# A change to a kernel

A Trainium2 kernel in raw Bass. Each change is traced through the code before it is run; then its result is given, and at the end why.

## The inputs

From the reference program:

~~~python
D_MODEL = 1024
BATCH = 1
SEQ = 1024
DEPTH = 1
MIX_W = D_MODEL
M_HEADS = 4
M_HEAD_DIM = MIX_W // (2 * M_HEADS)
M_W = M_HEADS * M_HEAD_DIM
M_CHUNK = 128
CONV_K = 5
N_GATE = 4 * M_HEADS
A_HEADS = 4
A_V_DIM = (MIX_W - M_W) // A_HEADS
A_NOPE = A_V_DIM
A_ROPE = A_NOPE // 2
A_W = A_HEADS * A_V_DIM
Q_LORA = 3 * D_MODEL // 8
KV_LORA = D_MODEL // 4
ROPE_BASE = 10000.0
Q_BLOCK = 128
N_GROUPS = 4
EXP_PER_GROUP = 8
N_EXPERTS = N_GROUPS * EXP_PER_GROUP
TOP_K = 2
D_EXPERT = D_MODEL // 2
MOE_BLOCK = 128
POS_OFFSET_MAX = 1024
LN_EPS = 1e-5
RMS_EPS = 1e-6
IN_SIZES = (M_W, M_W, M_W, M_W, N_GATE, Q_LORA, KV_LORA, A_ROPE)
N_IN = 4 * M_W + N_GATE + Q_LORA + KV_LORA + A_ROPE
kernel_name = 'hymba_mlstm_mla_hmoe_deepnorm_encoder'
_drawn_inputs = setup_inputs
def setup_inputs(seed: int = 0) -> dict:
    key = jax.random.key(seed)
    ks = iter(jax.random.split(key, 48))
    f32 = jnp.float32
    L, D = DEPTH, D_MODEL
    beta = (8.0 * DEPTH) ** -0.25
    def nrm(shape, scale):
        return scale * jax.random.normal(next(ks), shape, f32)
    x = nrm((BATCH, SEQ, D), 1.0)
    c = nrm((BATCH, D), 1.0)
    positions = (jnp.arange(SEQ, dtype=jnp.int32)[None, :]
                 + jax.random.randint(next(ks), (BATCH, 1), 0, POS_OFFSET_MAX, dtype=jnp.int32))
    fb = jnp.linspace(3.0, 6.0, M_HEADS, dtype=f32)
    zb = jnp.zeros((M_HEADS,), f32)
    gate_base = jnp.stack([zb, fb, zb, fb])
    return {
        'x': x,
        'c': c,
        'positions': positions,
        'w_ada': nrm((L, D, 6 * D), 0.5 * D ** -0.5),
        'b_ada': nrm((L, 6 * D), 0.02),
        'w_in': nrm((L, D, N_IN), D ** -0.5),
        'conv_w': nrm((L, CONV_K, 2 * M_W), CONV_K ** -0.5),
        'conv_b': nrm((L, 2 * M_W), 0.02),
        'gate_b': gate_base[None] + nrm((L, 4, M_HEADS), 0.1),
        'mh_norm_g': 1.0 + nrm((L, M_W), 0.02),
        'q_norm_g': 1.0 + nrm((L, Q_LORA), 0.02),
        'kv_norm_g': 1.0 + nrm((L, KV_LORA), 0.02),
        'w_uq': nrm((L, Q_LORA, A_HEADS * (A_NOPE + A_ROPE)), Q_LORA ** -0.5),
        'w_ukv': nrm((L, KV_LORA, A_HEADS * (A_NOPE + A_V_DIM)), KV_LORA ** -0.5),
        'attn_norm_g': 1.0 + nrm((L, A_W), 0.02),
        'w_out': nrm((L, MIX_W, D), beta * MIX_W ** -0.5),
        'ln1_g': 1.0 + nrm((L, D), 0.02),
        'ln1_b': nrm((L, D), 0.02),
        'w_rg': nrm((L, D, N_GROUPS), D ** -0.5),
        'b_rg': nrm((L, N_GROUPS), 0.01),
        'w_re': nrm((L, D, N_EXPERTS), D ** -0.5),
        'b_re': nrm((L, N_EXPERTS), 0.01),
        'w_gate': nrm((L, N_EXPERTS, D, D_EXPERT), D ** -0.5),
        'w_up': nrm((L, N_EXPERTS, D, D_EXPERT), D ** -0.5),
        'w_down': nrm((L, N_EXPERTS, D_EXPERT, D), beta * D_EXPERT ** -0.5),
        'ln2_g': 1.0 + nrm((L, D), 0.02),
        'ln2_b': nrm((L, D), 0.02),
    }
def setup_inputs(seed=0):
    import zlib
    import numpy as np
    out = dict(_drawn_inputs(seed))
    spreads = {}
    factors = {'conv_b': 8.0,
     'mh_norm_g': 22.0,
     'q_norm_g': 8.0,
     'kv_norm_g': 4.097,
     'attn_norm_g': 14.253,
     'b_rg': 8.0,
     'b_re': 5.828,
     'ln2_g': 7.73,
     'ln2_b': 7.83}
    for name, (base, spread) in spreads.items():
        noise = np.random.default_rng([zlib.crc32(name.encode()), seed]).standard_normal(out[name].shape)
        drawn = base * np.exp(spread * noise) if base else spread * noise
        out[name] = jnp.asarray(drawn.astype(out[name].dtype))
    for name, factor in factors.items():
        out[name] = (out[name] * factor).astype(out[name].dtype)
    return out
~~~

## The kernel

This version passes the check below. Parts that the changes do not touch are left out, as marked.

~~~python
from contextlib import ExitStack, contextmanager
import numpy as np
import concourse.bass as bass
from concourse import mybir
F32 = mybir.dt.float32
I32 = mybir.dt.int32
ALU = mybir.AluOpType
ACT = mybir.ActivationFunctionType
AX = mybir.AxisListType.X
P = 128
D = 1024
T = 1024
TT = T // P
KD = D // P
H = 4
HD = 128
QL, KVL, RO = 384, 256, 64
NTOK = 1744
E, EG, NG = 32, 8, 4
FE = 512
# ... lines 21 to 27 left out
EARLY = 2 * D // 512
# ... lines 29 to 35 left out
PC = 256
C_ID, C_UFW, C_UBW, C_E127, C_E0, C_ONE, C_MFW, C_MBW, C_US = (i * P for i in range(9))
C_SUM = 9 * P
# ... lines 39 to 66 left out
        self.eng, self.sem, self.n, self.off = eng, sem, 0, 0
    def link(self, ins):
        ins.then_inc(self.sem, 1)
        self.n += 1
        self.eng.wait_ge(self.sem, self.off + self.n if self.n else self.off)
# ... lines 72 to 87 left out
class Kernel:
    def __init__(self, nc, ins, out):
        self.nc, self.i, self.out = nc, ins, out
        self.ctx = ExitStack()
        self.live = []
        self.scratch_dram()
    def sb(self, name, shape, dt=F32, ctx=None):
        return (ctx or self.ctx).enter_context(self.nc.sbuf_tensor(name, shape, dt))
# ... lines 96 to 105 stand in the diff
        self.x1d = d("x1_rows", (T, D))
        self.ybuf = d("expert_rows", (2 * T, D))
        self.md = d("m_rows_by_head", (2, H, T))
        self.ad, self.bd = d("a_rows_by_head", (2 * H * T,)), d("log_f_sums", (2 * TT * H,))
    def build(self):
        nc = self.nc
        with self.ctx:
            self.ps = self.ctx.enter_context(nc.psum_tensor("ps", [P, 8, 512], F32))
            self.cst = self.sb("cst", [P, C_END])
            self.gate2 = self.sb("gate2", [P, D])
            self.lg = self.sb("logits", [P, TT, NG + E])
            self.br = self.sb("b_router", [P, NG + E])
            with ExitStack() as mix:
# ... lines 119 to 124 stand in the diff
                by_tile = lambda at, n: self.lat_in[:, TT * at:TT * (at + n)].rearrange("p (t n) -> p t n", t=TT)
                self.cq, self.ckv, self.kr = by_tile(0, QL), by_tile(QL, KVL), by_tile(QL + KVL, RO)
                self.gt = self.sb("gates", [P, TT, 16], ctx=mix)
                self.uT = self.sb("uT", [P, KD, T], ctx=mix)
                with ExitStack() as up:
                    self.vaug = self.sb("vaug", [P, TT, H, HD + 1], ctx=up)
                    with ExitStack() as first:
                        self.ca = self.sb("c_act", [P, KD], ctx=up)
                        self.wt = self.sb("w_in_tok", [P, KD, NTOK], ctx=first)
                        self.s_wqk = [self.sem(f"w_qk_loaded{j}") for j in range(2)]
                        self.w_qk = self.mod[:, 2:4, :].rearrange("p j (k n) -> p j k n", k=KD)
                        self.project_tokens()
# ... lines 137 to 143 stand in the diff
                self.attention()
                self.output_projection()
            self.clear_semaphores()
# ... lines 147 to 151 left out
    def project_tokens(self):
        nc, ps, cst, mod = self.nc, self.ps, self.cst, self.mod
        s_const, s_c, s_cact, s_brow = self.sem("const_loaded"), self.sem("c_loaded"), self.sem("c_activated"), self.sem("b_ada_loaded")
        s_w = [self.sem(f"w_ada_loaded{n}") for n in range(EARLY)]
        s_mm, s_part, s_col, s_bcol, s_mod = (self.sem(n) for n in ("mod_partial", "mod_partial_copied", "mod_columns", "b_ada_turned", "mod_ready"))
# ... lines 157 to 162 left out
        s_v, s_one = self.sem("proj_dve"), self.sem("ones_col")
# ... lines 164 to 171 left out
        with ExitStack() as x, nc.Block() as block:
            cc = self.sb("c_cols", [P, KD], ctx=x)
            brow = self.sb("b_ada_rows", [32, P], ctx=x)
            part = mod[:, 4, :].rearrange("p (j n) -> p j n", j=2)
# ... lines 176 to 185 left out
            def _(sp):
                sp.dma_start(cc[:], self.i["c"].rearrange("(p k) -> p k", k=KD)).then_inc(s_c, 16)
                sp.dma_start(xs[:, 0], x_t[0]).then_inc(s_x[0], 16)
                for n in range(EARLY):
                    sp.dma_start(w[n], w_ada[:, :, n * 512:n * 512 + 512]).then_inc(s_w[n], 16)
# ... lines 191 to 201 left out
            def _(pool):
                nc.gpsimd.memset(self.vaug[:, :, :, HD:HD + 1], 1.0).then_inc(s_one, 1)
            @block.vector
            def _(dve):
# ... lines 206 to 226 left out
                def values(t):
                    dve.wait_ge(s_g[0], t + 1)
                    nc.vector.tensor_copy(self.vaug[:, t, :, 0:HD], ps[:, 2, :].rearrange("p (h d) -> p h d", h=H)).then_inc(s_e[0], 1)
# ... lines 230 to 250 left out
            def _(act):
# ... lines 252 to 254 left out
                nc.scalar.activation(ca[:], cc[:], ACT.Silu).then_inc(s_cact, 1)
                def partial(n):
                    act.wait_ge(s_mm, n + 1)
                    if n > 1:
                        act.wait_ge(s_col, n - 1)
                    nc.scalar.copy(part[:, n % 2], ps[:, 2 + n % 2, :]).then_inc(s_part, 1)
                def std(t):
                    act.wait_ge(s_var, t + 1)
                    nc.scalar.activation(ve[:, 1:2], ve[:, 0:1], ACT.Sqrt).then_inc(s_std, 1)
# ... lines 264 to 272 left out
                def latents(t):
                    act.wait_ge(s_g[3], t + 1)
                    nc.scalar.copy(self.ckv[:, t, :], ps[:, 5, 0:256])
                    nc.scalar.copy(self.kr[:, t, :], ps[:, 5, 256:320]).then_inc(s_e[3], 1)
# ... lines 277 to 289 left out
            def _(pe):
                def partial(n):
                    if n > 1:
                        pe.wait_ge(s_part, n - 1)
                    pe.wait_ge(s_w[n], 16)
                    for k in range(KD):
                        j = 32 * (k % 4)
                        mm = nc.tensor.matmul(ps[j:j + 32, 2 + n % 2, :], ca[:, k:k + 1].to_broadcast([P, 32]), w[n][:, k, :],
                                              start=k < 4, stop=k >= 4)
                    mm.then_inc(s_mm, 1)
                def columns(n):
                    pe.wait_ge(s_part, n + 1)
                    for c in range(4):
                        o = ps[:, 6, n * 4 + c:n * 4 + c + 1]
                        mm = nc.tensor.matmul(o, part[:, n % 2, c * P:(c + 1) * P], self.c(C_SUM, 1), start=True, stop=True)
                    mm.then_inc(s_col, 1)
                def turn(t):
# ... lines 307 to 310 left out
                    for k in range(KD):
                        mm = nc.tensor.transpose(ps[:, k // 4, (k % 4) * P:(k % 4 + 1) * P], xn[:, t % 2, k * P:(k + 1) * P], ident)
                    mm.then_inc(s_tr, 1)
                def products(t, groups):
# ... lines 315 to 317 left out
                    for g in groups:
# ... lines 319 to 323 left out
                        for k in range(KD):
                            mm = nc.tensor.matmul(ps[:, 2 + g, 0:n], self.uT[:, k, t * P:(t + 1) * P], wt[:, k, c0:c0 + n],
                                                  start=k == 0, stop=k == KD - 1)
                        mm.then_inc(s_g[g], 1)
# ... lines 328 to 345 left out
    def project_channels(self, up):
        nc, ps = self.nc, self.ps
        s_w = self.s_wqk
        s_mm = [self.sem(f"qk_product{j}") for j in range(2)]
        s_raw = [self.sem(f"qk_raw{j}") for j in range(2)]
        s_cv = [self.sem(f"qk_conv{j}") for j in range(2)]
        s_act = [self.sem(f"qk_silu{j}") for j in range(2)]
        s_cw, s_v, s_pad = self.sem("conv_w_loaded"), self.sem("conv_dve"), self.sem("conv_pad")
        s_pos, s_sq, s_ms, s_std, s_tr, s_sin = (self.sem(n) for n in ("pos_loaded", "lat_squared", "lat_var", "lat_std", "angles_reduced", "sines"))
        s_gb, s_nf, s_e, s_l, s_lf, s_b, s_a = (self.sem(n) for n in (
            "gate_b_loaded", "neg_abs_f", "exp_f", "ln_f", "log_f_ready", "b_product", "a_by_head"))
        s_at, s_atc, s_ast, s_rows, s_M, s_mst, s_mt = (self.sem(n) for n in (
            "a_turned", "a_rows_copied", "a_rows_stored", "a_rows_loaded", "M_rows_ready", "M_rows_stored", "M_tile_loaded"))
# ... lines 359 to 364 stand in the diff
        self.wg = self.sb("wg", [P, 2, TT, H], ctx=up)
        self.dec = self.sb("decay", [P, 2, TT, H], ctx=up)
        self.emm = self.sb("exp_neg_m", [P, 2, TT, H], ctx=up)
        self.mb0 = self.sb("m_spread", [P, 2, H, P], ctx=up)
        self.s_mb = [[self.sem(f"ml_m_spread{d}{j}") for j in range(2)] for d in range(2)]
        self.s_lw = [self.sem(f"w_ada_late_loaded{j}") for j in range(2)]
        self.w_late0 = self.mod[:, 0:2, :].rearrange("p a (k n) -> p (a k) n", n=PC)
        w_ada = self.i["w_ada"].rearrange("(p k) n -> p k n", k=KD)
        with ExitStack() as x, nc.Block() as block:
            w = self.w_qk
            raw = self.sb("qk_raw", [P, 2, T + 4], ctx=x)
            acc = self.sb("qk_acc", [P, 2, T], ctx=x)
            cw = self.sb("conv_w", [P, 8, 6], ctx=x)
# ... lines 378 to 389 left out
            mcol = self.sb("m_col", [P, 2, 2, TT, H], ctx=x)
            mend = self.sb("m_end", [P, 2, 2, TT, H], ctx=x)
            mg = self.gate2[:, 0:H * HD]
            flat = lambda a: a.rearrange("p d c h -> p (d c h)")
            gt5 = self.gt[:].rearrange("p c (d y h) -> p y d c h", d=2, y=2)
            qkf = self.qkT[:].rearrange("p k t -> p (k t)")
            sq = qkf[:, 0:TT * QL].rearrange("p (t n) -> p t n", t=TT)
# ... lines 397 to 403 left out
            def _(sp):
# ... lines 405 to 407 left out
                with nc.allow_non_contiguous_dma("small convolution weights"):
                    for tap in range(5):
                        sp.dma_start(cw[:, :, tap], self.i["conv_w"][tap].rearrange("(c p) -> p c", p=P)).then_inc(s_cw, 16)
                    sp.dma_start(cw[:, :, 5], self.i["conv_b"].rearrange("(c p) -> p c", p=P)).then_inc(s_cw, 16)
                sp.dma_start(mg, self.i["mh_norm_g"].partition_broadcast(P)).then_inc(s_mg, 16)
                def weights(c):
                    sp.wait_ge(s_mm[c % 2], c // 2)
                    sp.dma_start(w[:, c % 2], w_q[:, :, c * P:(c + 1) * P]).then_inc(s_w[c % 2], 16)
# ... lines 416 to 436 left out
                for d in range(2):
                    at = d * (TT - 1) * P
                    sp.dma_start(self.mb0[:, d], self.md[d][:, at:at + P].partition_broadcast(P)).then_inc(self.s_mb[d][0], 16)
                sp.dma_start(self.w_late0, w_ada[:, :, EARLY * 512:EARLY * 512 + PC]).then_inc(self.s_lw[0], 16)
            @block.gpsimd
            def _(pool):
                nc.gpsimd.memset(step[:], 0.0).then_inc(s_zero, 1)
                pool.wait_ge(s_mg, 16)
                nc.gpsimd.tensor_tensor(self.hm[:], self.hm[:], mg.unsqueeze(1).to_broadcast([P, TT, H * HD]), ALU.mult).then_inc(s_gm, 1)
                pool.wait_ge(s_gm, 1)
            @block.tensor
            def _(pe):
                m_ = nc.tensor
                def products(c):
                    j = c % 2
                    pe.wait_ge(s_w[j], 16 * (c // 2 + 1))
                    if c > 1:
                        pe.wait_ge(s_raw[j], c // 2)
                    for half in range(2):
# ... lines 456 to 462 stand in the diff
                    mm = m_.matmul(ps[:, 4, d * 32:d * 32 + 32], self.c(u), lf[:, d].rearrange("p c h -> p (c h)"), start=True, stop=True)
                mm.then_inc(s_b, 1)
                products(1)
                pe.wait_ge(s_a, 1)
                m_.matmul(ps[0:64, 5, P:P + 1], flat(lf[:]), self.c(C_ONE, 1), start=True, stop=True)
                m_.transpose(ps[0:64, 5, 0:P], ahc[:].rearrange("p d h c -> p (d h c)"), self.c(C_ID)).then_inc(s_at, 1)
# ... lines 469 to 471 left out
                m_.transpose(ps[:, 6, 0:64], mT[:], self.cst[0:64, C_ID:C_ID + 64]).then_inc(s_mc, 1)
                products(6)
                pe.wait_ge(s_mb, 1)
                for d, e in enumerate((C_E127, C_E0)):
                    mm = m_.matmul(ps[:, 7, d * 64:d * 64 + 64], self.c(e), mcol[:, :, d].rearrange("p q c h -> p q (c h)"), start=True, stop=True)
                mm.then_inc(s_mb2, 1)
                products(7)
            @block.scalar
            def _(act):
                a = nc.scalar
                a.activation(sq, self.cq[:], ACT.Square).then_inc(s_sq, 1)
                a.activation(sq2, self.ckv[:], ACT.Square).then_inc(s_sq, 1)
                act.wait_ge(s_nf, 1)
                a.activation(flat(nf[:]), flat(nf[:]), ACT.Exp).then_inc(s_e, 1)
                act.wait_ge(s_e, 1)
                a.activation(flat(nf[:]), flat(nf[:]), ACT.Ln, bias=1.0).then_inc(s_l, 1)
                act.wait_ge(s_ms, 1)
                a.activation(self.rlat[:], self.rlat[:], ACT.Sqrt).then_inc(s_std, 1)
# ... lines 490 to 509 stand in the diff
                v = nc.vector
                v.memset(raw[:, :, 0:2], 0.0).then_inc(s_pad, 1)
                v.memset(raw[:, :, T + 2:T + 4], 0.0).then_inc(s_pad, 1)
# ... lines 513 to 518 left out
                v.scalar_tensor_tensor(out=flat(nf[:]), in0=f, scalar=-1.0, in1=f, op0=ALU.mult, op1=ALU.min).then_inc(s_nf, 1)
# ... lines 520 to 533 left out
                v.scalar_tensor_tensor(out=flat(lf[:]), in0=f, scalar=0.0, in1=flat(nf[:]), op0=ALU.min, op1=ALU.subtract).then_inc(s_lf, 1)
# ... lines 535 to 538 left out
                v.tensor_scalar(self.rlat[:, 1], self.rlat[:, 1], 1.0 / KVL, RMS_EPS, ALU.mult, ALU.add).then_inc(s_ms, 1)
# ... lines 540 to 550 left out
                def convolved(c):
                    j = c % 2
                    dve.wait_ge(s_raw[j], c // 2 + 1)
                    if c > 1:
                        dve.wait_ge(s_act[j], c // 2)
                    ch.link(v.tensor_scalar(acc[:, j], raw[:, j, 0:T], cw[:, c, 0:1], cw[:, c, 5:6], ALU.mult, ALU.add))
                    for tap in range(1, 5):
                        op = v.scalar_tensor_tensor(out=acc[:, j], in0=raw[:, j, tap:tap + T], scalar=cw[:, c, tap:tap + 1],
                                                    in1=acc[:, j], op0=ALU.mult, op1=ALU.add)
                        if tap < 4:
# ... lines 561 to 566 stand in the diff
                    ch.link(v.tensor_tensor(flat(self.acol[:]), flat(g2[:, 0]), flat(bcol[:]), ALU.subtract))
                    v.tensor_copy(ahc[:], self.acol[:].rearrange("p d c h -> p d h c")).then_inc(s_a, 1)
                def turned():
# ... lines 570 to 577 left out
                def m_columns():
                    dve.wait_ge(s_mc, 1)
                    ch.link(v.tensor_copy(mcol[:, 1], ps[:, 6, 0:64].rearrange("p (d h c) -> p d c h", d=2, h=H)))
                    v.tensor_tensor(flat(mcol[:, 0]), flat(mcol[:, 1]), flat(bcol[:]), ALU.add).then_inc(s_mb, 1)
                def factors():
# ... lines 583 to 592 left out
                    op.then_inc(s_f, 1)
# ... lines 594 to 596 left out
                convolved(1)
                turned()
                convolved(2)
                convolved(3)
                maxima()
                convolved(4)
                convolved(5)
# ... lines 604 to 610 stand in the diff
        S = {n: [self.sem(f"ml_{n}{d}") for d in range(2)] for n in N}
        s_mb = self.s_mb
        s_v, s_c0 = self.sem("ml_dve"), self.sem("ml_state0")
        s_lw = self.s_lw
        s_lb = [self.sem(f"b_ada_late_loaded{r}") for r in range(4)]
# ... lines 616 to 621 stand in the diff
            mb = [self.mb0, mb1]
            cst8 = sb("Caug", [P, 2, H, HD + 1])
            den = sb("den", [P, 2, H])
            hn = HD + 1
            w_late = [self.w_late0, sb("w_ada_late", [P, KD, PC])[:]]
            part = sb("late_partial", [P, PC])
            late_rows = [self.mod[:, 2, :], self.mod[:, 3, :], self.mod[:, 4, :], self.gate2[:]]
            late = lambda n: late_rows[n // 4][:, n % 4 * PC:(n % 4 + 1) * PC]
            HALVES = [(i, d) for i in range(TT) for d in range(2)]
# ... lines 631 to 633 left out
            def _(sp):
                def modulation(n):
                    if n > 1:
                        sp.wait_ge(s_lp, n - 1)
                    at = EARLY * 512 + n * PC
                    sp.dma_start(w_late[n % 2], w_ada[:, :, at:at + PC]).then_inc(s_lw[n % 2], 16)
                def maxima(i, d):
                    if i > 1:
                        sp.wait_ge(S["mm"][d], i - 1)
                        sp.wait_ge(S["a"][d], i - 1)
                    sp.dma_start(mb[i % 2][:, d], self.md[d][:, cols(i, d)].partition_broadcast(P)).then_inc(s_mb[d][i % 2], 16)
# ... lines 645 to 651 left out
                maxima(*HALVES[4])
                maxima(*HALVES[5])
                for k in range(len(HALVES) - 2):
                    modulation(k + 2)
                    if k + 6 < len(HALVES):
# ... lines 657 to 662 stand in the diff
                def decays(i, d):
                    c = chunk(i, d)
                    act.wait_ge(s_mb[d][i % 2], 16 * (i // 2 + 1))
                    if i > 0:
                        act.wait_ge(S["q"][d], i)
                    for h in range(H):
                        op = a.activation(ab[:, d, h, :], mb[i % 2][:, d, h, :], ACT.Exp, bias=self.mext[:, d, c + 1, h:h + 1], scale=-1.0)
                    op.then_inc(S["a"][d], 1)
                    act.wait_ge(S["mm"][d], i + 1)
# ... lines 672 to 688 left out
                for k in range(len(HALVES)):
                    if k + 3 < len(HALVES):
                        decays(*HALVES[k + 3])
                    act.wait_ge(s_lp, k + 1)
                    if k > 0:
                        act.wait_ge(s_ls, k)
                    a.copy(part[:], ps[:, 7, 0:PC]).then_inc(s_lpc, 1)
# ... lines 696 to 698 left out
            def _(pe):
# ... lines 700 to 743 left out
                def partial(n):
# ... lines 745 to 750 left out
                    m.then_inc(s_lp, 1)
                def spread(n):
                    pe.wait_ge(s_lpc, n + 1)
                    t.matmul(ps[:, 7, PC:2 * PC], self.c(C_SUM), part[:], start=True, stop=True).then_inc(s_ls, 1)
# ... lines 755 to 770 left out
            def _(dve):
# ... lines 772 to 774 left out
                def masked(i, d):
                    dve.wait_ge(s_mb[d][i % 2], 16 * (i // 2 + 1))
                    if i > 0:
                        dve.wait_ge(S["p"][d], i)
                    v.tensor_tensor(w[:, d], mb[i % 2][:, d], self.c((C_MFW, C_MBW)[d]).unsqueeze(1).to_broadcast([P, H, P]), ALU.add).then_inc(S["mm"][d], 1)
# ... lines 780 to 789 left out
                def rows(i, d):
# ... lines 791 to 797 left out
                    v.tensor_tensor(self.hdir[:, d, c:c + 1, :].rearrange("p a (b h e) -> p (a b) h e", b=2, h=2),
                                    po[:, :, :, 0:HD], den4.to_broadcast([P, 2, 2, HD]), ALU.mult).then_inc(S["h"][d], 1)
# ... lines 800 to 822 left out
                for k, (i, d) in enumerate(HALVES):
# ... lines 824 to 829 left out
                    if k + 2 < len(HALVES):
                        weighted(*HALVES[k + 2])
                modulated(len(HALVES) - 1)
    def attention(self):
        with ExitStack() as at:
            self.latent_projections(at)
# ... lines 836 to 842 stand in the diff
        self.qnT = self.sb("qnT", [P, TT + 1, H, P], ctx=at)
        self.qrT = self.sb("qrT", [P, TT + 1, 2, P], ctx=at)
        self.knT = self.sb("knT", [P, H, T], ctx=at)
        self.krT = self.sb("krT", [P, T], ctx=at)
        self.va = self.sb("va", [P, TT, H * HD], ctx=at)
        s_cen, s_sq, s_var, s_std = (self.sem(n) for n in ("mln_centred", "mln_squared", "mln_var", "mln_std"))
# ... lines 849 to 861 stand in the diff
            tmp = self.sb("qr_tmp", [P, H, 32], ctx=x)
# ... lines 863 to 872 stand in the diff
                nc.gpsimd.memset(self.qrT[:, TT:TT + 1], 0.0)
            @block.vector
            def _(dve):
                v = nc.vector
                ch = Chain(dve, s_v)
                for s in (s_kne, s_qrot):
                    dve.sem_inc(s, 1)
                def norm(t):
# ... lines 881 to 883 left out
                    v.tensor_tensor(tn[:, QL:QL + KVL].unsqueeze(1), self.ckv[:, bass.ds(t, 1), :],
                                    self.rlat[:, 1, bass.ds(t, 1)].unsqueeze(2).to_broadcast([P, 1, KVL]), ALU.mult).then_inc(s_n, 1)
                def rotate(t):
                    dve.wait_ge(s_kn, t + 1)
                    v.tensor_copy(self.knT[:, :, bass.ds(t * P, P)], ps[:, 3, :].rearrange("p (h t) -> p h t", h=H)).then_inc(s_kne, 1)
                    dve.wait_ge(s_qr, t + 1)
# ... lines 890 to 899 left out
                    v.tensor_tensor(qr[:, :, 32:64], qr[:, :, 32:64], tmp[:], ALU.add).then_inc(s_qrot, 1)
                def centred(t):
                    ch.link(v.tensor_tensor(hf(t), hf(t), hb(t), ALU.add))
                    ch.link(v.tensor_reduce(sm[:, 0], hf(t), AX, ALU.add))
                    ch.link(v.tensor_scalar_mul(sm[:, 0], sm[:, 0], 1.0 / HD))
                    v.tensor_tensor(hf(t), hf(t), bc(sm[:, 0]), ALU.subtract).then_inc(s_cen, 1)
                    dve.wait_ge(s_cen, t + 1)
                def variance(t):
                    dve.wait_ge(s_sq, t + 1)
                    ch.link(v.tensor_reduce(sm[:, 1], sq, AX, ALU.add))
                    v.tensor_scalar(sm[:, 1], sm[:, 1], 1.0 / HD, LN_EPS, ALU.mult, ALU.add).then_inc(s_var, 1)
                def gated(t):
                    dve.wait_ge(s_std, t + 1)
                    ch.link(v.reciprocal(sm[:, 1], sm[:, 1]))
# ... lines 914 to 934 stand in the diff
                def turned(t, j):
                    act.wait_ge(s_tr, t + 2)
                    for l in range(NL):
                        op = a.mul(cT[:, j, l, :], ps[:, l // 4, (l % 4) * P:(l % 4 + 1) * P], gg[:, l:l + 1])
                    op.then_inc(s_cT, 1)
                    a.copy(self.krT[:, bass.ds(t * P, P)], ps[:, NL // 4, (NL % 4) * P:(NL % 4 + 1) * P]).then_inc(s_tre, 1)
                def copies(t):
                    act.wait_ge(s_qn, t + 1)
                    a.copy(self.qnT[:, bass.ds(t, 1)], ps[:, 2, :].rearrange("p (a h t) -> p a h t", a=1, h=H)).then_inc(s_qne, 1)
                    act.wait_ge(s_va, t + 1)
                    a.copy(self.va[:, bass.ds(t, 1), :], ps[:, 5, :].rearrange("p (a n) -> p a n", a=1)).then_inc(s_vae, 1)
                    act.wait_ge(s_qrt, t + 2)
                    a.copy(self.qrT[:, bass.ds(t, 1)], ps[:, 6, 0:2 * P].rearrange("p (a b t) -> p a b t", a=1, b=2)).then_inc(s_qrte, 1)
                def squared(t):
                    act.wait_ge(s_cen, t + 1)
                    if t > 0:
                        act.wait_ge(s_var, t)
                    a.activation(sq, hf(t), ACT.Square).then_inc(s_sq, 1)
                def std(t):
# ... lines 954 to 974 stand in the diff
                    pe.wait_ge(s_kr, t + 1)
                    pe.wait_ge(s_tre, t + 1)
                    for j in range(NL + 1):
                        m = m_.transpose(ps[:, j // 4, (j % 4) * P:(j % 4 + 1) * P], tn[:, j * P:(j + 1) * P], ident)
# ... lines 979 to 995 stand in the diff
                        for k in range(nq):
                            m = m_.matmul(ps[:, 2, h * P:(h + 1) * P], wq[:, k, h * 192:h * 192 + P], cT[:, j, k, :],
                                          start=k == 0, stop=k == nq - 1)
                    m.then_inc(s_qn, 1)
                    pe.wait_ge(s_vae, t + 1)
                    for k in range(KVL // P):
                        m = m_.matmul(ps[:, 5, :], cT[:, j, nq + k, :], wkv[:, k, :].rearrange("p (h e) -> p h e", h=H)[:, :, HD:],
                                      start=k == 0, stop=k == KVL // P - 1)
                    m.then_inc(s_va, 1)
                    pe.wait_ge(s_qrot, t + 2)
# ... lines 1006 to 1015 left out
    def attend(self):
        nc, ps = self.nc, self.ps
        s_q, s_S, s_nm, s_p, s_t, s_td, s_ta, s_o, s_oe, s_v = (self.sem(n) for n in (
            "q_tile", "pair_scores", "neg_max", "probs", "probs_turned", "pT_dve", "pT_act", "attn_out", "attn_copied", "att_dve"))
        with ExitStack() as x, nc.Block() as block:
# ... lines 1021 to 1032 left out
            def _(pe):
                m_ = nc.tensor
# ... lines 1035 to 1073 left out
            def _(act):
                a = nc.scalar
                a.copy(qs[:], self.qnT[:, 0])
                a.copy(qrs[:], self.qrT[:, 0]).then_inc(s_q, 1)
                def exponent(n, j):
                    act.wait_ge(s_nm, n + 1)
                    a.activation(pb[:, j, :], ps[:, 2 * j:2 * j + 2, :].rearrange("p a b -> p (a b)"), ACT.Exp,
                                 bias=nm[:, j:j + 1], scale=ASCALE, accum_out=rs[:, j:j + 1]).then_inc(s_p, 1)
                def turned(n, j):
                    act.wait_ge(s_t, n + 1)
                    if j == 0:
                        a.copy(pT[:, 0, 4:8, :], ps[:, 5, :].rearrange("p (k t) -> p k t", k=4)).then_inc(s_ta, 1)
                    else:
                        a.copy(pT[:, 1].rearrange("p k t -> p (k t)"), ps[:, 4:6, :].rearrange("p a b -> p (a b)")).then_inc(s_ta, 1)
                with act.Fori(0, TT) as t:
                    for g in range(2):
# ... lines 1090 to 1093 left out
                        if g == 0:
                            act.wait_ge(s_S, t * 2 + 2)
                            a.copy(qs[:], self.qnT[:, bass.ds(t + 1, 1)].rearrange("p a h t -> p (a h) t"))
                            a.copy(qrs[:], self.qrT[:, bass.ds(t + 1, 1)].rearrange("p a h t -> p (a h) t")).then_inc(s_q, 1)
# ... lines 1098 to 1131 left out
    def output_projection(self):
        nc, ps, mod = self.nc, self.ps, self.mod
        s_x, s_w, s_ag, s_row, s_v, s_osq, s_oms, s_ostd, s_oan = (self.sem(n) for n in (
# ... lines 1135 to 1141 left out
        with ExitStack() as x, nc.Block() as block:
# ... lines 1143 to 1160 left out
            def _(sp):
# ... lines 1162 to 1165 left out
                with nc.allow_non_contiguous_dma("narrow router weights"):
                    sp.dma_start(wr[:, :, 0:NG], self.i["w_rg"].rearrange("(p k) n -> p k n", p=P)).then_inc(s_w, 16)
                    sp.dma_start(wr[:, :, NG:], self.i["w_re"].rearrange("(p k) n -> p k n", p=P)).then_inc(s_w, 16)
# ... lines 1169 to 1180 left out
            def _(act):
                a = nc.scalar
                def squared(t):
                    if t > 0:
                        act.wait_ge(s_osq, t)
                    a.activation(sqh[:], self.oa[:, t, :], ACT.Square, accum_out=ro[:, t:t + 1]).then_inc(s_osq, 1)
                def turned(t):
                    for half in range(2):
# ... lines 1189 to 1191 left out
                        a.copy(hT[:, t % 2, 4 * half:4 * half + 4, :].rearrange("p k t -> p (k t)"), ps[:, half, :]).then_inc(s_hT, 1)
# ... lines 1193 to 1198 left out
                def u2_turned(t):
# ... lines 1200 to 1202 left out
                    a.copy(uT[:].rearrange("p k t -> p (k t)"), ps[:, 4:6, :].rearrange("p a b -> p (a b)")).then_inc(s_uT, 1)
                def logits(t):
                    act.wait_ge(s_l, t + 1)
                    a.copy(self.lg[:, t, :], ps[:, 6, 0:NG + E]).then_inc(s_le, 1)
# ... lines 1207 to 1227 left out
            def _(pe):
                m_ = nc.tensor
# ... lines 1230 to 1254 left out
                def logits(t):
# ... lines 1256 to 1258 left out
                    else:
                        pe.wait_ge(s_w, 32)
# ... lines 1261 to 1278 left out
            def _(dve):
                v = nc.vector
                ch = Chain(dve, s_v)
                def attn_rows(t0, t1, n):
                    dve.wait_ge(s_osq, t1)
                    v.tensor_scalar(ro[:, t0:t1], ro[:, t0:t1], 1.0 / (H * HD), RMS_EPS, ALU.mult, ALU.add).then_inc(s_oms, 1)
# ... lines 1285 to 1325 left out
    def experts(self):
        nc, ps, ctx = self.nc, self.ps, self.ctx
        s_v, s_d, s_e, s_d2, s_e2, s_A, s_rank, s_cols, s_rows, s_tbl = (self.sem(n) for n in (
# ... lines 1329 to 1332 left out
        s_w = [self.sem(f"{n}_loaded") for n in ("w_gate", "w_up", "w_down")]
# ... lines 1334 to 1348 left out
        s_cv, s_var, s_std, s_o, s_st = (self.sem(n) for n in ("cb_dve", "varC", "stdC", "out_ready", "out_stored"))
# ... lines 1350 to 1352 left out
        with ExitStack() as x, nc.Block() as block:
            sb = lambda n, s, dt=F32: self.sb(n, s, dt, ctx=x)
            wg, wu = sb("w_gate_sb", [P, 2, KD, FE]), sb("w_up_sb", [P, 2, KD, FE])
# ... lines 1356 to 1495 left out
            def _(pe):
                m_ = nc.tensor
# ... lines 1498 to 1817 left out
~~~

## The check

Each version is built for the chip and then run in the instruction-level simulator with its race detector on. The run must end, and the outputs must be finite and agree with the reference within bounds. A version can fail by a data race, a semaphore race, a deadlock, NaN or inf, wrong values, a read of memory that it has not written, or a refusal by the build. The simulator fills memory that was never written with NaN and refuses most reads of bytes that still belong to an earlier tile.

## Change 1, to the kernel above

~~~diff
--- before.py
+++ after.py
@@ -96,10 +96,10 @@
     def sem(self, name):
         self.live.append(self.nc.alloc_semaphore(name=name))
         return self.live[-1]
-    def clear_semaphores(self):
-        self.nc.clear_and_free_semaphores(self.live)
+    def clear_semaphores(self, kept=()):
+        self.nc.clear_and_free_semaphores([s for s in self.live if not any(s is k for k in kept)])
         self.nc.all_engine_barrier()
-        self.live = []
+        self.live = list(kept)
     def scratch_dram(self):
         d = lambda n, s, dt=F32: self.nc.dram_tensor(n, s, dt, kind="Internal").ap()
         self.u2d = d("u2_rows", (T, D))
@@ -119,6 +119,7 @@
                 self.mod = self.sb("mod", [P, 5, D], ctx=mix)
                 self.rlat = self.sb("lat_rstd", [P, 2, TT], ctx=mix)
                 self.tab = self.sb("sin_cos", [P, 2, TT, 32], ctx=mix)
+                self.lat_g = self.sb("lat_g", [P, QL // P + KVL // P], ctx=mix)
                 self.kr2 = self.sb("kr_rotated", [P, TT, 2, RO], ctx=mix)
                 self.hm = self.sb("mlstm_rows", [P, TT, H * HD], ctx=mix)
                 self.lat_in = self.sb("lat_in", [P, TT * (QL + KVL + RO)], ctx=mix)
@@ -137,7 +138,7 @@
                     self.qkT = self.sb("qkT", [P, 8, T], ctx=up)
                     self.project_channels(up)
                     self.mlstm(up)
-                self.clear_semaphores()
+                self.clear_semaphores(kept=[*self.s_gg, self.s_wkv])
                 self.s_wo = self.sem("w_out_loaded")
                 self.wo = self.uT[:]
                 self.oa = self.lat_in[:, 0:TT * H * HD].rearrange("p (t n) -> p t n", t=TT)
@@ -359,6 +360,8 @@
         s_mc, s_mb, s_mb2, s_f, s_fin, s_zero = (self.sem(n) for n in (
             "M_columns_turned", "m_copied", "m_end_spread", "factors_in", "factors_out", "steps_cleared"))
         s_mg, s_gm = self.sem("mh_g_loaded"), self.sem("gate_gain_ready")
+        s_lmm, s_lraw, s_lcv = (self.sem(n) for n in ("qk_last_product", "qk_last_raw", "qk_last_conv"))
+        SPLIT = [(0, T // 2 - 2), (T // 2 - 2, T)]
         w_q = self.i["w_in"].rearrange("(k p) n -> p k n", p=P)
         self.acol = self.sb("a_col", [P, 2, TT, H], ctx=up)
         self.mext = self.sb("m_prev", [P, 2, TT + 2, H], ctx=up)
@@ -456,7 +459,10 @@
                         for k in range(KD):
                             mm = m_.matmul(ps[:, 2 * j + half, :], w[:, j, k, :], self.uT[:, k, half * 512:half * 512 + 512],
                                            start=k == 0, stop=k == KD - 1)
-                    mm.then_inc(s_mm[j], 1)
+                        if c == 7:
+                            mm.then_inc(s_lmm, 1)
+                    if c < 7:
+                        mm.then_inc(s_mm[j], 1)
                 products(0)
                 pe.wait_ge(s_lf, 1)
                 for d, u in enumerate((C_UFW, C_UBW)):
@@ -490,20 +496,27 @@
                 act.wait_ge(s_tr, 1)
                 a.activation(self.tab[:], self.tab[:], ACT.Sin).then_inc(s_sin, 1)
                 act.wait_ge(s_pad, 2)
-                for c in range(8):
+                for c in range(7):
                     j = c % 2
                     act.wait_ge(s_mm[j], c // 2 + 1)
                     if c > 1:
                         act.wait_ge(s_cv[j], c // 2)
                     a.copy(raw[:, j, 2:T + 2], ps[:, 2 * j:2 * j + 2, :].rearrange("p a b -> p (a b)")).then_inc(s_raw[j], 1)
-                    if c == 7:
-                        act.wait_ge(s_mb, 1)
-                        a.activation(flat(self.emm[:]), flat(mcol[:, 0]), ACT.Exp, scale=-1.0).then_inc(s_fin, 1)
-                        act.wait_ge(s_f, 1)
-                        a.activation(flat(self.wg[:]), flat(self.wg[:]), ACT.Exp).then_inc(s_fin, 1)
-                        a.activation(flat(self.dec[:]), flat(self.dec[:]), ACT.Exp).then_inc(s_fin, 1)
                     act.wait_ge(s_cv[j], c // 2 + 1)
                     a.activation(self.qkT[:, c, :], acc[:, j, :], ACT.Silu).then_inc(s_act[j], 1)
+                act.wait_ge(s_cv[1], 3)
+                act.wait_ge(s_lmm, 1)
+                a.copy(raw[:, 1, 2:T // 2 + 2], ps[:, 2, :]).then_inc(s_lraw, 1)
+                act.wait_ge(s_mb, 1)
+                a.activation(flat(self.emm[:]), flat(mcol[:, 0]), ACT.Exp, scale=-1.0).then_inc(s_fin, 1)
+                act.wait_ge(s_f, 1)
+                a.activation(flat(self.wg[:]), flat(self.wg[:]), ACT.Exp).then_inc(s_fin, 1)
+                a.activation(flat(self.dec[:]), flat(self.dec[:]), ACT.Exp).then_inc(s_fin, 1)
+                act.wait_ge(s_lmm, 2)
+                a.copy(raw[:, 1, T // 2 + 2:T + 2], ps[:, 3, :]).then_inc(s_lraw, 1)
+                for n, (t0, t1) in enumerate(SPLIT):
+                    act.wait_ge(s_lcv, n + 1)
+                    a.activation(self.qkT[:, 7, t0:t1], acc[:, 1, t0:t1], ACT.Silu).then_inc(s_act[1], 1)
             @block.vector
             def _(dve):
                 ch = Chain(dve, s_v)
@@ -561,6 +574,19 @@
                             ch.link(op)
                     op.then_inc(s_cv[j], 1)
                     dve.wait_ge(s_cv[j], c // 2 + 1)
+                def convolved_last():
+                    dve.wait_ge(s_act[1], 3)
+                    for n, (t0, t1) in enumerate(SPLIT):
+                        dve.wait_ge(s_lraw, n + 1)
+                        part = acc[:, 1, t0:t1]
+                        ch.link(v.tensor_scalar(part, raw[:, 1, t0:t1], cw[:, 7, 0:1], cw[:, 7, 5:6], ALU.mult, ALU.add))
+                        for tap in range(1, 5):
+                            op = v.scalar_tensor_tensor(out=part, in0=raw[:, 1, t0 + tap:t1 + tap], scalar=cw[:, 7, tap:tap + 1], in1=part,
+                                                        op0=ALU.mult, op1=ALU.add)
+                            if tap < 4:
+                                ch.link(op)
+                        op.then_inc(s_lcv, 1)
+                        dve.wait_ge(s_lcv, n + 1)
                 def columns():
                     dve.wait_ge(s_b, 1)
                     ch.link(v.tensor_copy(flat(bcol[:]), ps[:, 4, 0:64]))
@@ -604,7 +630,7 @@
                 m_columns()
                 convolved(6)
                 factors()
-                convolved(7)
+                convolved_last()
     def mlstm(self, up):
         nc, ps = self.nc, self.ps
         N = ("mm", "w", "a", "sc", "kt", "p", "kw", "q", "o", "cm", "h", "cn")
@@ -616,6 +642,8 @@
         s_lp, s_lpc, s_ls, s_late = (self.sem(n) for n in ("late_partial", "late_partial_copied", "late_spread", "late_ready"))
         w_ada = self.i["w_ada"].rearrange("(p k) n -> p k n", k=KD)
         self.hdir = self.uT[:].rearrange("p (d a) (c n) -> p d (a c) n", d=2, c=2)
+        self.s_gg, self.s_wkv = [self.sem(f"lat_g_loaded{j}") for j in range(2)], self.sem("w_ukv_loaded")
+        self.wkv = self.mod[:, 0:2, :]
         with ExitStack() as x, nc.Block() as block:
             sb = lambda n, s: self.sb(n, s, ctx=x)
             mb1, w, ab, p, q, kw = (sb(n, [P, 2, H, P]) for n in ("m_spread_odd", "W", "ab", "pT", "qs", "kw"))
@@ -657,6 +685,11 @@
                         maxima(*HALVES[k + 6])
                     if k % 4 == 1 and k // 4 < 3:
                         bias(k // 4 + 1)
+                with nc.allow_non_contiguous_dma("gains with a channel to a partition"):
+                    sp.dma_start(self.lat_g[:, 0:QL // P], self.i["q_norm_g"].rearrange("(k p) -> p k", p=P)).then_inc(self.s_gg[0], 16)
+                    sp.dma_start(self.lat_g[:, QL // P:], self.i["kv_norm_g"].rearrange("(k p) -> p k", p=P)).then_inc(self.s_gg[1], 16)
+                sp.wait_ge(s_lp, len(HALVES) - 1)
+                sp.dma_start(self.wkv, self.i["w_ukv"].rearrange("(k p) n -> p k n", p=P)).then_inc(self.s_wkv, 16)
             @block.scalar
             def _(act):
                 a = nc.scalar
@@ -836,7 +869,7 @@
             self.attend()
     def latent_projections(self, at):
         nc, ps = self.nc, self.ps
-        s_w, s_gg, s_v = self.sem("w_lat_loaded"), self.sem("lat_g_loaded"), self.sem("lat_dve")
+        s_w, s_wkv, s_gg, s_v = self.sem("w_uq_loaded"), self.s_wkv, self.s_gg, self.sem("lat_dve")
         s_n, s_kr, s_tr, s_cT, s_tre = (self.sem(n) for n in ("lat_normed", "kr_tile", "lat_transposed", "latT_ready", "krT_copied"))
         s_qn, s_kn, s_qr, s_va = (self.sem(n) for n in ("qn_product", "kn_product", "qr_product", "va_product"))
         s_qne, s_kne, s_qrot, s_vae, s_qrt, s_qrte = (self.sem(n) for n in ("qn_copied", "kn_copied", "qr_rotated", "va_copied", "qr_transposed", "qrT_copied"))
@@ -849,13 +882,13 @@
         NL = QL // P + KVL // P
         with ExitStack() as x, nc.Block() as block:
             wq = self.sb("w_uq", [P, QL // P, H * (HD + RO)], ctx=x)[:]
-            wkv = self.sb("w_ukv", [P, KVL // P, H * 2 * HD], ctx=x)[:]
-            sq = self.mod[:, 0, 0:H * HD].rearrange("p (h e) -> p h e", h=H)
+            wkv = self.wkv
+            sq = self.sb("mln_sq", [P, H, HD], ctx=x)[:]
             sm = self.sb("mln_sum", [P, 2, H], ctx=x)
             by_head = lambda ap: ap.rearrange("p (h e) -> p h e", h=H)
             hf, hb, hm = (lambda t: by_head(self.hdir[:, 0, t, :])), (lambda t: by_head(self.hdir[:, 1, t, :])), (lambda t: by_head(self.hm[:, t, :]))
             bc = lambda ap: ap.unsqueeze(2).to_broadcast([P, H, HD])
-            gg = self.sb("lat_g", [P, NL], ctx=x)
+            gg = self.lat_g
             tn = self.sb("lat_tile", [P, QL + KVL + 2 * RO], ctx=x)
             cT = self.sb("latT", [P, 2, NL, P], ctx=x)
             qr = self.sb("qr_tile", [P, H, RO], ctx=x)
@@ -863,10 +896,6 @@
             @block.sync
             def _(sp):
                 sp.dma_start(wq, self.i["w_uq"].rearrange("(k p) n -> p k n", p=P)).then_inc(s_w, 16)
-                sp.dma_start(wkv, self.i["w_ukv"].rearrange("(k p) n -> p k n", p=P)).then_inc(s_w, 16)
-                with nc.allow_non_contiguous_dma("gains with a channel to a partition"):
-                    sp.dma_start(gg[:, 0:QL // P], self.i["q_norm_g"].rearrange("(k p) -> p k", p=P)).then_inc(s_gg, 16)
-                    sp.dma_start(gg[:, QL // P:NL], self.i["kv_norm_g"].rearrange("(k p) -> p k", p=P)).then_inc(s_gg, 16)
             @block.gpsimd
             def _(pool):
                 nc.gpsimd.memset(self.qnT[:, TT:TT + 1], 0.0)
@@ -914,21 +943,22 @@
                     ch.link(v.tensor_tensor(hf(t), hf(t), bc(sm[:, 1]), ALU.mult))
                     v.tensor_tensor(hm(t), hm(t), hf(t), ALU.mult)
                 norm(0)
+                centred(0)
+                variance(0)
                 for t in range(TT):
                     if t + 1 < TT:
                         norm(t + 1)
-                    if t > 0:
-                        gated(t - 1)
-                    centred(t)
+                    gated(t)
+                    if t + 1 < TT:
+                        centred(t + 1)
                     rotate(t)
-                    variance(t)
-                gated(TT - 1)
+                    if t + 1 < TT:
+                        variance(t + 1)
             @block.scalar
             def _(act):
                 a = nc.scalar
                 for s in (s_qne, s_vae, s_tre, s_qrte):
                     act.sem_inc(s, 1)
-                act.wait_ge(s_gg, 32)
                 def key_tile(t):
                     act.wait_ge(s_tr, t + 1)
                     a.copy(tn[:, QL + KVL:].rearrange("p (a b c) -> p a b c", a=1, b=2), self.kr2[:, bass.ds(t, 1)]).then_inc(s_kr, 1)
@@ -954,21 +984,25 @@
                     act.wait_ge(s_var, t + 1)
                     a.activation(sm[:, 1], sm[:, 1], ACT.Sqrt).then_inc(s_std, 1)
                 key_tile(0)
+                squared(0)
+                act.wait_ge(s_gg[0], 16)
+                act.wait_ge(s_gg[1], 16)
                 turned(0, 0)
+                std(0)
                 for t in range(TT):
                     if t + 1 < TT:
                         key_tile(t + 1)
                         turned(t + 1, (t + 1) % 2)
-                    squared(t)
+                        squared(t + 1)
                     copies(t)
-                    std(t)
+                    if t + 1 < TT:
+                        std(t + 1)
             @block.tensor
             def _(pe):
                 m_ = nc.tensor
                 ident = self.c(C_ID)
                 pe.sem_inc(s_tr, 1)
                 pe.sem_inc(s_qrt, 1)
-                pe.wait_ge(s_w, 32)
                 nq = QL // P
                 def turn(t):
                     pe.wait_ge(s_n, t + 1)
@@ -979,17 +1013,19 @@
                     m.then_inc(s_tr, 1)
                 def products1(t, j):
                     pe.wait_ge(s_cT, t + 1)
-                    pe.wait_ge(s_qrot, t + 1)
-                    for k in range(nq):
-                        m = m_.matmul(ps[:, 4, 0:H * RO], cT[:, j, k, :], wq[:, k, :].rearrange("p (h e) -> p h e", h=H)[:, :, HD:],
-                                      start=k == 0, stop=k == nq - 1)
-                    m.then_inc(s_qr, 1)
+                    pe.wait_ge(s_wkv, 16)
                     pe.wait_ge(s_kne, t + 1)
                     for h in range(H):
                         for k in range(KVL // P):
                             m = m_.matmul(ps[:, 3, h * P:(h + 1) * P], wkv[:, k, h * 256:h * 256 + P], cT[:, j, nq + k, :],
                                           start=k == 0, stop=k == KVL // P - 1)
                     m.then_inc(s_kn, 1)
+                    pe.wait_ge(s_w, 16)
+                    pe.wait_ge(s_qrot, t + 1)
+                    for k in range(nq):
+                        m = m_.matmul(ps[:, 4, 0:H * RO], cT[:, j, k, :], wq[:, k, :].rearrange("p (h e) -> p h e", h=H)[:, :, HD:],
+                                      start=k == 0, stop=k == nq - 1)
+                    m.then_inc(s_qr, 1)
                 def products2(t, j):
                     pe.wait_ge(s_qne, t + 1)
                     for h in range(H):
~~~

### Trace

1. The hunks in the diff's order.
- `clear_semaphores(kept)`: clears and frees all live semaphores but the kept ones.
- `lat_g` moves into `mix`, [P, 5] F32.
- The call after `mlstm` keeps `s_gg[0]`, `s_gg[1]`, `s_wkv`.
- `project_channels`: new `s_lmm`, `s_lraw`, `s_lcv`, and `SPLIT` = (0, 510), (510, 1024).
- `products(7)` increments `s_lmm` per half (banks 2, 3) instead of `s_mm[1]`.
- Scalar: loop of 7, then a split tail for channel block 7.
- Vector: `convolved_last` replaces `convolved(7)`.
- `mlstm`: allocates `s_gg`, `s_wkv`; `self.wkv = self.mod[:, 0:2, :]`; three late loads.
- `latent_projections`: `wkv` aliases `mod`, `sq` gets its own buffer, the loads leave, the Vector and Scalar loops shift by one tile, and `products1` puts bank 3 before bank 4.

2. Are the convolution halves covered? The first copy writes `raw[:, 1, 2:514]`. Outputs 0..509 with taps 0..4 read raw 0..513: pads 0..1 and copied 2..513. The second copy writes 514..1025. Outputs 510..1023 read raw 510..1027, which are old columns, the new ones and the pad 1026..1027. The second copy runs while the first half is convolved, but that convolution ends at index 513 and the copy begins at 514. The byte ranges are disjoint.

3. Who holds `raw[1]` and `acc[1]` before block 7? Blocks 1, 3, 5 bring `s_cv[1]` to 3, and `act.wait_ge(s_cv[1], 3)` precedes the first copy. `acc[1]` was last read by the Silu of c=5, which makes `s_act[1]` 3; `convolved_last` waits for 3. Within a half the taps are linked, and the last tap increments `s_lcv` and is waited for. Scalar waits `s_lcv` 1 and 2 before the matching Silu; 0:510 and 510:1024 cover row 7 of `qkT`.

4. PSUM: `products(7)` waits `s_raw[1]` >= 3, so c=5 has left banks 2 and 3. The half-0 group's last matmul raises `s_lmm` to 1; Scalar then reads bank 2 while PE writes bank 3. The Trainium skill's PSUM page calls only the same bank and quadrant a collision. Bank 3 is read after `s_lmm` 2, and the matmul itself carries the increment, as that page requires.

5. Does a wait still want the lost increments? `s_mm[1]` now ends at 3, `s_raw[1]` at 3, `s_cv[1]` at 3. `weights(7)` waits `s_mm[1]` >= 3. The Scalar loop's largest odd c is 5, wanting 3. Vector's `convolved` is called up to 6. `s_act[1]` reaches 5 and its largest printed wait is 3. Some sync lines and `factors` are left out; no printed wait wants the fourth.

6. Can the tail block? Scalar waits `s_lmm` 1, then `s_mb`, then `s_f`, then `s_lmm` 2. `s_mb` comes from `m_columns()`, before `convolved(6)`; `s_f` from `factors()`, before `convolved_last()`. PE reaches `products(7)` after `s_mb` and `s_mb2`. Vector first needs `s_lraw` after `factors()`. The old code also put the block-7 copy ahead of the `s_mb` wait, so no cycle arises.

7. Is `mod[:, 0:2]` free when `w_ukv` lands? It is `w_late0`, used by even n. `HALVES` has 16 entries, so the last even n is 14. `partial(14)` makes `s_lp` 15, and the load waits `len(HALVES) - 1` = 15. `modulation(14)` was issued earlier and consumed by that partial; `modulation(15)` writes the other buffer. `late_rows` uses rows 2, 3, 4 and `gate2`. Shape: w_ukv is [256, 1024], giving [128, 2, 1024], which is exact. The loop's last `modulation` is n=15 and waits for 14, so the new wait for 15 is reachable from the 16 partials.

8. Do the loads survive the clear? They may be in flight at the end of the block. Their three semaphores are excluded by identity, and `sem` returns the object stored in `live`. `mod` and `lat_g` belong to `mix`, so the bytes stay allocated. Scalar waits both `s_gg` for 16 before `turned(0, 0)`, the first reader of `gg`. PE waits `s_wkv` 16 before its first `wkv` matmul. Each DMA has its own semaphore, the full 16 that the Trainium skill's DMA page asks for. The kept three stay in `live` and are cleared at the next clear, after these waits. No new semaphore can take their numbers, since they are not freed.

9. `w_uq` keeps `s_w`, one DMA, 16. PE no longer waits at its start; `turn` reads only `tn` and `ident`. The `wq` reads in `products1` and later in `products2` follow `pe.wait_ge(s_w, 16)`.

10. Swapped products: bank 3 waits `s_kne` >= t+1, which is the initial 1 plus t copies by `rotate`. Bank 4 waits `s_qrot` >= t+1 in the same way. Vector consumes `s_kn` before `s_qr`, which matches the new order. Was the earlier `s_qrot` wait guarding bank 3? No: bank 3's only printed reader is the `knT` copy, which carries `s_kne`.

11. Shifted loops, t=0. Vector: norm(0), centred(0), variance(0) waiting `s_sq` 1. Scalar: key_tile(0), squared(0) on `s_cen` 1, turned(0) on `s_tr` 2, std(0) on `s_var` 1. turn(0) needs norm(0) and key_tile(0), both issued ahead of those waits. Then Vector does norm(1), gated(0) on `s_std` 1, centred(1), rotate(0), variance(1). Scalar does key_tile(1), turned(1), squared(1) on `s_cen` 2 and `s_var` 1, copies(0), std(1).

12. Cycle question in a middle trip, t=3: squared(4) wants centred(4), which follows norm(4) and gated(3). gated(3) needs std(3), already issued by Scalar in the previous trip. copies(3) wants rotate(3) through PE; rotate(3) follows centred(4) and needs `products1(3)`, which needs turned(3). variance(4) wants squared(4), before copies(3). std(4) wants variance(4), after rotate(3). The chain moves forward. PE's loop order is left out and is unchanged. Last trip, t=7: gated(7), rotate(7), copies(7); std(7) was done in trip 6 and all eight tiles are gated.

13. Small buffers: `sm[:, 1]` is rewritten by variance(t+1) after gated(t), whose reading multiply is linked. `sm[:, 0]` is rewritten by centred(t+1) after `s_cen` t+1 was waited for. `sq` is rewritten by squared(t+1) only after `s_var` t+1, which follows the linked reduce. gated(t)'s unlinked last multiply touches tile t, while centred(t+1) touches tile t+1. None of these conflicts.

14. Operands: `sq` is [P, 4, 128] in SBUF, the shape `hf(t)` has. In the latent block 8 KiB goes and 2 KiB comes; elsewhere `lat_g` adds 20 bytes per partition. The growth is small, and the full total cannot be formed from the printed lines.

15. No fault found. The riskiest new access is the `w_ukv` load into `mod[:, 0:2]` while `mlstm` ends, crossing the semaphore clear. It is closed by `sp.wait_ge(s_lp, len(HALVES) - 1)` before it and `pe.wait_ge(self.s_wkv, 16)`, written with the local name `s_wkv`, after it. What remains is the hidden lines and how the partial clear behaves. The forecast is a pass.

Verdict before the run: it passes the check (chance of passing: 88 in 100).

### Result

The version passed the check. It also gave the right result on a Trainium2 chip.

## Why change 1 passed

A near version failed with a semaphore race:

~~~text
SemaphoreRace: Pool (I-2754) clears semaphore 219:lat_g_loaded from 32 to 0 but is not ordered after these increments of it, which may then land after it:
  SP (I-1426) (incremented it to 16)
  SP (I-1427) (incremented it to 32)
~~~

From that version to this one:

~~~diff
--- before.py
+++ after.py
@@ -97,8 +97,8 @@
         self.live.append(self.nc.alloc_semaphore(name=name))
         return self.live[-1]
-    def clear_semaphores(self):
-        self.nc.clear_and_free_semaphores(self.live)
+    def clear_semaphores(self, kept=()):
+        self.nc.clear_and_free_semaphores([s for s in self.live if not any(s is k for k in kept)])
         self.nc.all_engine_barrier()
-        self.live = []
+        self.live = list(kept)
     def scratch_dram(self):
         d = lambda n, s, dt=F32: self.nc.dram_tensor(n, s, dt, kind="Internal").ap()
@@ -139,5 +139,5 @@
                     self.project_channels(up)
                     self.mlstm(up)
-                self.clear_semaphores()
+                self.clear_semaphores(kept=[*self.s_gg, self.s_wkv])
                 self.s_wo = self.sem("w_out_loaded")
                 self.wo = self.uT[:]
@@ -643,5 +643,5 @@
         w_ada = self.i["w_ada"].rearrange("(p k) n -> p k n", k=KD)
         self.hdir = self.uT[:].rearrange("p (d a) (c n) -> p d (a c) n", d=2, c=2)
-        self.s_gg, self.s_wkv = self.sem("lat_g_loaded"), self.sem("w_ukv_loaded")
+        self.s_gg, self.s_wkv = [self.sem(f"lat_g_loaded{j}") for j in range(2)], self.sem("w_ukv_loaded")
         self.wkv = self.mod[:, 0:2, :]
         with ExitStack() as x, nc.Block() as block:
@@ -687,6 +687,6 @@
                         bias(k // 4 + 1)
                 with nc.allow_non_contiguous_dma("gains with a channel to a partition"):
-                    sp.dma_start(self.lat_g[:, 0:QL // P], self.i["q_norm_g"].rearrange("(k p) -> p k", p=P)).then_inc(self.s_gg, 16)
-                    sp.dma_start(self.lat_g[:, QL // P:], self.i["kv_norm_g"].rearrange("(k p) -> p k", p=P)).then_inc(self.s_gg, 16)
+                    sp.dma_start(self.lat_g[:, 0:QL // P], self.i["q_norm_g"].rearrange("(k p) -> p k", p=P)).then_inc(self.s_gg[0], 16)
+                    sp.dma_start(self.lat_g[:, QL // P:], self.i["kv_norm_g"].rearrange("(k p) -> p k", p=P)).then_inc(self.s_gg[1], 16)
                 sp.wait_ge(s_lp, len(HALVES) - 1)
                 sp.dma_start(self.wkv, self.i["w_ukv"].rearrange("(k p) n -> p k n", p=P)).then_inc(self.s_wkv, 16)
@@ -986,5 +986,6 @@
                 key_tile(0)
                 squared(0)
-                act.wait_ge(s_gg, 32)
+                act.wait_ge(s_gg[0], 16)
+                act.wait_ge(s_gg[1], 16)
                 turned(0, 0)
                 std(0)
~~~

The place where this could most easily break is the clear after `mlstm`. The loads of `lat_g` and `w_ukv` are issued at the end of that block, and nothing printed in the block waits for them; their waits stand in `latent_projections`, after the clear. What keeps it right is `self.clear_semaphores(kept=[*self.s_gg, self.s_wkv])`: the three semaphores are neither cleared nor freed there, and `self.live = list(kept)` hands them to the next clear, which comes after `act.wait_ge(s_gg[0], 16)`, `act.wait_ge(s_gg[1], 16)` and `pe.wait_ge(s_wkv, 16)`.

The near version called `self.clear_semaphores()`, which cleared everything live. Its message says so: Pool (I-2754) clears `lat_g_loaded` "from 32 to 0" unordered after the increments of SP (I-1426) and SP (I-1427). Those are likely the two gain loads. `w_ukv_loaded` had the same exposure by the code; the message does not name it.

The deciding rule, that a clear must be ordered after the increments it wipes, comes from the message. The near version also shared one semaphore between the two gain loads with a wait for 32, the sum of both; the message does not complain of that, and splitting it alone without `kept` is not run.

The trace in hindsight. The forecast was right. Step 8 decided it: the three semaphores "are excluded by identity", stay in `live`, and are cleared after their waits. Steps 7 and 15 rightly singled out the `w_ukv` load into `mod[:, 0:2]`, whose wait for 15 follows `partial(14)`, the last even partial.

Step 11 says "turn(0) needs norm(0) and key_tile(0), both issued ahead of those waits". On Vector and Scalar that holds. Recounted: 1 + 1 gives `s_tr` 2. 

Steps 5, 12 and 14 rested partly on left-out lines: sync waits, PE's loop order, the space total. The pass settles those doubts for the checker, and the step 15 doubt about the partial clear.

To carry over. When a load is moved ahead of a bulk semaphore clear while its wait stays behind it, check that its semaphore is left out of that clear, and is still cleared later, after the wait.
